# Two-layer SSM, convolutional-FFN and differential-attention network with adaptive norms

A Trainium2 kernel in raw Bass, and a series of changes to it. Each change is traced through the code, then its result is given.

The residual stream `X` stays in SBUF, while SP streams weight units into two `w_raw` slots that ACT and the DVE split into high and low parts for the PE. Each stage has one function for each engine that works in it, and semaphores counted per unit, block or head order them; `barrier` separates larger phases. Attention runs four loop trips of two heads. In each head the PE forms q, k and v, then eight blocks of scores; the DVE adds the bias and takes the row maximum, ACT exponentiates, and Pool and the DVE combine the two probability maps in `a_`. The head's output passes through `v_t`, is normalised there, and Pool saves it to `o_dram` by DMA.

## The inputs

The reference program's inputs, by name, type and shape:

~~~text
x: float32 [1, 1024, 1024]
c: float32 [1, 1024]
norm_g: float32 [2, 4, 1024]
w_ada: float32 [2, 1024, 6144]
b_ada: float32 [2, 6144]
e_w_in: float32 [1, 1024, 3616]
e_conv_w: float32 [1, 5, 1536]
e_conv_b: float32 [1, 1536]
e_dt_bias: float32 [1, 2, 16]
e_a_log: float32 [1, 2, 16]
e_d_skip: float32 [1, 16]
e_ssm_norm: float32 [1, 1024]
e_pool_w: float32 [1, 4, 256, 256]
e_pool_scale: float32 [1, 1024]
e_w_out: float32 [1, 2048, 1024]
o_w_qkv: float32 [1, 1024, 3072]
o_lam_q1: float32 [1, 64]
o_lam_k1: float32 [1, 64]
o_lam_q2: float32 [1, 64]
o_lam_k2: float32 [1, 64]
o_subln: float32 [1, 128]
o_w_o: float32 [1, 1024, 1024]
rel_table: float32 [32, 8]
f_w_up: float32 [2, 1024, 5632]
f_conv_w: float32 [2, 3, 2816]
f_conv_b: float32 [2, 2816]
f_w_down: float32 [2, 2816, 1024]
~~~

## The kernel

This version passes the check below. Parts that the changes do not touch are left out, as marked.

~~~python
from contextlib import ExitStack, contextmanager
import numpy as np
import concourse.bass as bass
from concourse import mybir
P = 128
SEQ = 1024
D = 1024
KT = D // P
CH = SEQ // P
HALF = 512
SSM_HEADS, SSM_HEAD_DIM, SSM_GROUPS, SSM_STATE = 16, 64, 2, 128
HPG = SSM_HEADS // SSM_GROUPS
SSM_XBC = 1024 + 2 * SSM_GROUPS * SSM_STATE
POOL_WINDOWS = (2, 4, 8, 16)
ATT_HEADS, ATT_DH = 8, 64
FF = 2816
FT = FF // P
EPS = 1e-6
LAM_INIT = 0.8 - 0.6 * float(np.exp(-0.3))
MASKED = -float(2 ** 100)
STRIP = 2048 - P
F32 = mybir.dt.float32
F32R = mybir.dt.float32r
ALU = mybir.AluOpType
ACT = mybir.ActivationFunctionType
AX = mybir.AxisListType
ds = bass.ds
P_BADA, P_C, P_SSMN, P_PSC, P_SUBLN = 0, 96, 104, 112, 120
P_NG, P_CW = 0, 64
P_FCW, P_FCB, P_CB = 0, 66, 110
U_DT, U_U, U_XS, U_Z = 0, 1, 9, 21
U_OUTB, U_OUTA = 29, 37
U_FFN0, U_ATT, U_WO, U_FFN1 = 45, 111, 135, 143
U_END = 209
UNITS_FFN = 66
ADA_START = 8
ADA_AFTER = {0: 0, **{1 + j: n for j, n in enumerate((2, 2, 2, 2, 1, 1, 1, 1))}}
class Tick:
    def __init__(self, sem, unit=1):
        self.sem, self.unit, self.n, self.i, self.per = sem, unit, 0, None, 0
    def at(self, back=0):
        v = (self.n - back) * self.unit
        return v if self.i is None else v + self.i * (self.per * self.unit)
    def next(self, k=1):
        self.n += k
        return self.at()
# ... lines 47 to 57 left out
def build(nc, io, out, stop="end", dbg=None):
    ctx = ExitStack()
    with ctx:
        base = (nc.sbuf_base + 31) // 32 * 32
        KB = 1024
        def at(name, kb, shape, dt=F32):
            return nc.alloc_sbuf_tensor_at(name, shape, dt, offset=base + int(kb * KB))
        def sem(name):
            return ctx.enter_context(nc.semaphore(name))
        X = at("x_res", 0, [P, KT, SEQ])
# ... lines 68 to 72 left out
        AR = 120
# ... lines 74 to 76 left out
        O = at("mix_out", AR + 49, [P, KT, SEQ])
# ... lines 78 to 81 left out
        CPW = 1028
        cp = at("conv_in", AR + 64, [P, 2, CPW])
        ca = at("conv_acc", AR + 72.25, [P, 2, SEQ])
        UPW = 1040
# ... lines 86 to 92 left out
        MS = AR + 82
# ... lines 94 to 105 left out
        pG = ctx.enter_context(nc.psum_tensor("psum_gemm", [P, 2, 1024], F32))
        pM = ctx.enter_context(nc.psum_tensor("psum_misc", [P, 2, 1024], F32))
        def scratch(name, shape):
            return nc.dram_tensor(name, shape, F32, kind="Internal").ap()
# ... lines 110 to 138 left out
        s_dbg = sem("dbg")
        def unit_src(w, kt0, nk, c0, cw):
            return w.rearrange("(k p) n -> p k n", p=P)[:, ds(kt0, nk), ds(c0, cw)]
        def load_unit(sp, u0, i, src):
            s, nk = u0 % 2, src.shape[1]
            if u0 >= 2:
                sp.wait_ge(s_lo, u0 - 1 + 2 * i)
            sp.dma_start(w_raw[:, s, :].rearrange("p (k c) -> p k c", k=nk), src).then_inc(s_loaded[s], 16)
        def split_hi(act, u0, i=0):
            s = u0 % 2
            act.wait_ge(s_loaded[s], 16 * (u0 // 2 + 1) + 16 * i)
            if u0 >= 2:
                act.wait_ge(s_used, u0 - 1 + 2 * i)
            act.activation(w_hi[:, s], w_raw[:, s], ACT.Copy).then_inc(s_hi, 1)
        def split_lo(dve, u0, i=0):
            s = u0 % 2
            dve.wait_ge(s_hi, u0 + 1 + 2 * i)
            dve.tensor_tensor(w_lo[:, s], w_raw[:, s], w_hi[:, s].bitcast(F32), ALU.subtract).then_inc(s_lo, 1)
# ... lines 157 to 172 left out
        def barrier(eng, who):
            phases[who] = phases.get(who, 0) + 1
            eng.drain().then_inc(s_phase, 1)
            eng.wait_ge(s_phase, 4 * phases[who])
        tk = {}
        def tick(who, s):
            return tk.setdefault((who, s.name), Tick(s))
# ... lines 180 to 188 left out
        def stats_pe(pe):
# ... lines 190 to 197 left out
            for c in range(CH):
                last = pe.matmul(pM[:, 0, c * P:(c + 1) * P], rs[:, c:c + 1].to_broadcast([P, P]), ident[:],
                                 start=True, stop=True)
            last.then_inc(s_R, 1)
        def stats_dve(dve):
            t = tick("dve", s_std)
            dve.wait_ge(s_std, t.next())
            dve.reciprocal(rs[:, 0:8], std[:, 0:8]).then_inc(s_rs, 1)
# ... lines 206 to 219 left out
        def norm_pool(pool, a, b):
            t, l = tick("pool", s_t1), tick("pool", s_nl)
            for k in range(KT):
                pool.wait_ge(s_t1, t.next())
                if k >= 2:
                    pool.wait_ge(s_nl, l.at() + k - 1)
                pool.tensor_scalar(t2[:, k % 2], t1[:, k % 2], a(k), b(k), ALU.mult, ALU.add).then_inc(s_t2, 1)
            l.next(KT)
        def norm_act(act, src):
            stats_act(act, src)
            t = tick("act", s_t2)
            for k in range(KT):
                act.wait_ge(s_t2, t.next())
                act.activation(Hh[:, k], t2[:, k % 2], ACT.Copy).then_inc(s_nh, 1)
        def residual_dve(dve, g):
# ... lines 235 to 237 left out
            for k in range(KT + 1):
                if k < KT:
                    dve.tensor_tensor(t1[:, k % 2], O[:, k], pM[:, 0], ALU.mult).then_inc(s_t1, 1)
                if k >= 1:
                    dve.wait_ge(s_t1, t.next())
                    dve.scalar_tensor_tensor(X[:, k - 1], t1[:, (k - 1) % 2], g(k - 1), X[:, k - 1],
                                             ALU.mult, ALU.add).then_inc(s_res, 1)
                    dve.wait_ge(s_res, tick("dve", s_res).next())
        def residual_pool(pool):
            tick("pool", s_t1).next(KT)
# ... lines 248 to 267 left out
        def a_of(n):
            return lambda k: coef[:, n, k:k + 1]
        def mod_of(layer, which):
            return lambda k: mods[:, layer * 48 + which * 8 + k:layer * 48 + which * 8 + k + 1]
# ... lines 272 to 288 left out
        def ada_load(sp, b):
            s = b % 2
            if b >= 2:
                sp.wait_ge(s_adaU, b - 1)
            l, c = divmod(b * 256, 6 * D)
            sp.dma_start(ada_w[:, s], unit_src(io["w_ada"][l], 0, 8, c, 256)).then_inc(s_adaL[s], 16)
        w_in = io["e_w_in"][0]
        w_out = io["e_w_out"][0]
# ... lines 297 to 305 left out
        def sp_program(sp):
            n_par = 0
            def prow(tile, r0, ap):
                nonlocal n_par
                sp.dma_start(rows[r0:r0 + ap.shape[0], tile, :], ap).then_inc(s_par, 16)
                n_par += 1
# ... lines 312 to 328 left out
            for u in range(2):
                load_unit(sp, u, 0, unit_src(w_in, 0, 8, in_cols(u), P))
            sp.wait_ge(s_phase, 4)
            sp.dma_start(pool_w[:], io["e_pool_w"][0].rearrange("g (k p) d -> p (g k) d", p=P)).then_inc(s_pconst, 16)
            sp.dma_start(edge[:], io["pool_edge"].rearrange("(o g) e -> o g e", o=1).to_broadcast([P, 4, 16])
                         ).then_inc(s_pconst, 16)
            load_unit(sp, 2, 0, unit_src(w_in, 0, 8, in_cols(2), P))
            for u in range(0, U_OUTB):
                if 3 <= u + 3 < U_OUTB:
                    load_unit(sp, u + 3, 0, unit_src(w_in, 0, 8, in_cols(u + 3), P))
                for b in plan.get(u, []):
                    ada_load(sp, b)
            stream_rest(sp)
        def stream_rest(sp):
            def pairs(u0, n, src):
                with sp.Fori(0, n // 2) as i:
                    for s in range(2):
                        load_unit(sp, u0 + s, i, src(2 * i + s))
            def peek(u):
                for k in range(2):
                    load_unit(sp, u + k, 0, unit_src(w_in, 0, 8, 0, P))
            if stop == "inproj":
                return peek(U_OUTB)
            pairs(U_OUTB, 8, lambda j: unit_src(w_out, 8, 8, j * P, P))
            if stop == "gate":
                return peek(U_OUTA)
            pairs(U_OUTA, 8, lambda j: unit_src(w_out, 0, 8, j * P, P))
            if stop in ("mix0", "res0"):
                return peek(U_FFN0)
            ffn_stream(sp, 0, U_FFN0)
            if stop == "ffn0":
                return peek(U_ATT)
            wq = io["o_w_qkv"][0]
            with sp.Fori(0, 4) as i:
                for hh in range(2):
                    for j in range(3):
                        u = U_ATT + 3 * hh + j
                        s = u % 2
                        sp.wait_ge(s_lo, u - 1 + 6 * i)
                        sp.dma_start(w_raw[:, s, :].rearrange("p (k c) -> p k c", k=8),
                                     unit_src(wq, 0, 8, j * D + hh * P + i * 256, P)).then_inc(s_loaded[s], 16)
            pairs(U_WO, 8, lambda j: unit_src(io["o_w_o"][0], 0, 8, j * P, P))
            if stop == "wo":
                return peek(U_FFN1)
            ffn_stream(sp, 1, U_FFN1)
        def ffn_stream(sp, layer, u0):
            wu, wd = io["f_w_up"][layer], io["f_w_down"][layer]
            with sp.Fori(0, 5) as i:
                for j in range(12):
                    u = u0 + j
                    s = u % 2
                    sp.wait_ge(s_lo, u - 1 + 12 * i)
                    if j < 8:
                        src = unit_src(wu, 0, 8, (j % 2) * FF + (j // 2) * P + i * 512, P)
                    else:
                        src = unit_src(wd, i * 4, 4, (j - 8) * 256, 256)
                    sp.dma_start(w_raw[:, s, :].rearrange("p (k c) -> p k c", k=src.shape[1]), src
                                 ).then_inc(s_loaded[s], 16)
            for j in range(4):
                load_unit(sp, u0 + 60 + j, 0, unit_src(wu, 0, 8, (j % 2) * FF + (20 + j // 2) * P, P))
            for j in range(2):
                load_unit(sp, u0 + 64 + j, 0, unit_src(wd, 20, 2, j * 512, 512))
        def setup_pool(pool):
            pool.memset(ident[:], 0.0).then_inc(s_ident, 1)
# ... lines 393 to 399 left out
        PR = (121, 124, 122, 66)
# ... lines 401 to 417 left out
        def setup_act(act):
            act.wait_ge(s_parC, 4)
            act.activation(cs_c[:], par[:, 0, P_C:P_C + 8], ACT.Silu).then_inc(s_cs, 1)
        def setup_dve(dve):
# ... lines 422 to 428 left out
            dve.wait_ge(s_parC, 4)
            dve.tensor_tensor(mods[:, 0:16], pM[:, 1, 512:528], par[:, 0, 0:16], ALU.add).then_inc(s_mods, 1)
            dve.wait_ge(s_mods, 1)
            scale_coef(dve, 0, 0)
        def scale_coef(dve, layer, half):
            m = mods[:, layer * 48 + half * 24 + 8:layer * 48 + half * 24 + 16]
            g = par[:, 1, P_NG + layer * 32 + half * 16:P_NG + layer * 32 + half * 16 + 8]
            dve.scalar_tensor_tensor(coef[:, layer * 4 + half * 2], m, 1.0, g, ALU.add, ALU.mult).then_inc(s_small, 1)
        def gate_coef(dve, layer, half):
            m = mods[:, layer * 48 + half * 24 + 16:layer * 48 + half * 24 + 24]
            g = par[:, 1, P_NG + layer * 32 + half * 16 + 8:P_NG + layer * 32 + half * 16 + 16]
            dve.tensor_tensor(coef[:, layer * 4 + half * 2 + 1], m, g, ALU.mult).then_inc(s_small, 1)
        def ev_in_wait(pe, q, i=0):
            if q >= 2:
                pe.wait_ge(s_evin[q % 2], q // 2 + i)
        def inproj_pe(pe):
            def unit(u, i=0):
                pe.wait_ge(s_lo, u + 1 + 2 * i)
                ev_in_wait(pe, u, i)
                gemm_tile(pe, u, pG[:, u % 2], rh=Hh, rl=Hl).then_inc(s_used, 1)
# ... lines 449 to 523 left out
        def inproj_dve(dve):
# ... lines 525 to 553 left out
            with loop(dve, 6, ((ch, 8),)) as i:
                for s in range(2):
                    u = U_XS + s
                    dve.wait_ge(s_evin[u % 2], u // 2 + 1 + i)
                    for k in range(5):
                        w = par[:, 1, ds(P_CW + k * 12 + s + 2 * i, 1)]
                        o, x_ = ca[:, s], cp[:, s, k:k + SEQ]
                        if k == 0:
                            dve.tensor_scalar(o, x_, w, par[:, 2, ds(P_CB + s + 2 * i, 1)], ALU.mult, ALU.add
                                              ).then_inc(s_cch, 1)
                        else:
                            dve.wait_ge(s_cch, ch.next())
                            dve.scalar_tensor_tensor(o, x_, w, o, ALU.mult, ALU.add
                                                     ).then_inc(s_cch if k < 4 else s_conv, 1)
                    split_lo(dve, u + 2, i)
            for j in range(8):
                split_lo(dve, U_Z + j + 2)
            dve.wait_ge(s_adaU, 48)
            dve.tensor_tensor(mods[:, 16:96], pM[:, 1, 528:608], par[:, 0, 16:96], ALU.add).then_inc(s_mods, 1)
            dve.wait_ge(s_mods, 2)
            for l in range(2):
# ... lines 575 to 578 left out
        def inproj_pool(pool):
# ... lines 580 to 583 left out
            for j in range(8):
# ... lines 585 to 588 left out
                for lv, (src, dst, off, lo, hi) in enumerate(((up, ta, None, 1, 1040), (ta, tb, 1, 2, 1039),
# ... lines 590 to 592 left out
                    if lv:
                        pool.wait_ge(s_win, adds)
                    pool.tensor_tensor(dst[:, s, lo:hi], src[:, s, l:l + n], src[:, s, r:r + n], ALU.add
                                       ).then_inc(s_win, 1)
                    adds += 1
# ... lines 598 to 608 left out
        def yp_save(pool, g):
            for m in range(2):
                pool.wait_ge(s_ype, 4 * g + 2 * m + 2)
                pool.dma_start(yp_dram[2 * g + m], ca[:, m]).then_inc(s_yps[m], 16)
# ... lines 613 to 615 left out
        def split_O_act(act, n, loaded):
            act.wait_ge(s_ypl, 16 * (n + 1))
            for k in range(KT):
                act.activation(Hh[:, k], O[:, k], ACT.Copy).then_inc(s_oh, 1)
        def split_O_dve(dve, n):
            for k in range(KT):
                dve.wait_ge(s_oh, KT * n + k + 1)
                dve.tensor_tensor(Hl[:, k], O[:, k], Hh[:, k].bitcast(F32), ALU.subtract).then_inc(s_ol, 1)
        def gemm8_pe(pe, u0, ev, k_wait=None):
            def body(i, s):
                pe.wait_ge(s_lo, u0 + s + 1 + 2 * i)
                gemm_tile(pe, u0 + s, pG[:, s], rh=Hh, rl=Hl, k_wait=k_wait if i is first else None
                          ).then_inc(s_used, 1)
# ... lines 629 to 635 left out
        def outb_pe(pe):
            gemm8_pe(pe, U_OUTB, s_evb, lambda k: pe.wait_ge(s_ol, k + 1))
# ... lines 638 to 646 left out
        def outb_dve(dve):
            split_O_dve(dve, 0)
            for j in range(8):
                split_lo(dve, U_OUTB + j + 2)
        def outb_pool(pool):
            pool.dma_start(O[:], yp_dram.rearrange("k p s -> p k s")).then_inc(s_ypl, 16)
            for j in range(8):
                pool.wait_ge(s_evb, j + 1)
                pool.dma_start(acc_dram[j], O[:, j % 2]).then_inc(s_accs[j % 2], 16)
            for s in range(2):
                pool.wait_ge(s_accs[s], 64)
        xS = at("x_S", 32, [P, CH, 1024])
        yS = at("y_S", 64, [P, CH, 1024])
        BS = at("B_S", AR + 48, [P, CH, 256])
# ... lines 661 to 683 left out
        E_ = at("decays", AR, [P, 2, 2, SEQ])
# ... lines 685 to 704 left out
        NC_CONST = 14
        def ssd1_pool(pool):
            pool.dma_start(dtT[:], dt_dram).then_inc(s_sdl, 16)
            pool.dma_start(dskip[:], io["e_d_skip"].to_broadcast([P, 16])).then_inc(s_sdl, 16)
            pool.dma_start(dtb[:], io["e_dt_bias"].rearrange("a b c -> a (b c)").to_broadcast([P, 32])).then_inc(s_sdl, 16)
            pool.dma_start(alog[:], io["e_a_log"].rearrange("a b c -> a (b c)").to_broadcast([P, 32])).then_inc(s_sdl, 16)
            pool.memset(tri[:], 1.0).then_inc(s_sc, 1)
            pool.memset(mask[:], 0.0).then_inc(s_sc, 1)
# ... lines 713 to 758 left out
        def ssd1_act(act):
            for c in range(0, CH, 2):
                act.wait_ge(s_xst[0], c // 2 + 1)
                act.activation(xS[:, c], pG[:, 0], ACT.Copy).then_inc(s_xsc[0], 1)
            for g in range(2):
                act.wait_ge(s_g, g + 1)
                act.activation(Gm[:, g], pM[:, g], ACT.Copy).then_inc(s_gc, 1)
        def ssd1_dve(dve):
            for c in range(1, CH, 2):
                dve.wait_ge(s_xst[1], c // 2 + 1)
                dve.tensor_copy(xS[:, c], pG[:, 1]).then_inc(s_xsc[1], 1)
            dve.wait_ge(s_bt, 1)
            for h in range(2):
                dve.tensor_copy(BS[:, 4 * h:4 * h + 4].rearrange("p c n -> p (c n)"), pM[:, h]).then_inc(s_bc, 1)
        def ssd2_dve(dve):
            n = [0]
            def then(ins):
                ins.then_inc(s_sp, 1)
                n[0] += 1
                dve.wait_ge(s_sp, n[0])
# ... lines 779 to 835 left out
        def diag_pe(pe):
# ... lines 837 to 847 left out
            for h in range(SSM_HEADS):
                for d in range(2):
# ... lines 850 to 852 left out
                    for n in range(2):
# ... lines 854 to 856 left out
                        for c in range(4 * n, 4 * n + 4):
                            pe.matmul(pG[:, d, c * P:(c + 1) * P], NT2[:, c * P:(c + 1) * P],
                                      selR[:, hd:hd + 1].to_broadcast([64, P]), start=False, stop=False,
                                      skip_group_check=True)
                        last = pe.matmul(o, identR[:], maskR[:, d:d + 1].to_broadcast([P, 4, P]), start=False, stop=True)
                    last.then_inc(s_dif[d], 1)
                if h >= 1:
                    y_of(h - 1)
            y_of(SSM_HEADS - 1)
        def diag_act(act):
            for h in range(SSM_HEADS):
                if h >= 2:
                    act.wait_ge(s_y, h - 1)
                for d in range(2):
                    act.wait_ge(s_dif[d], h + 1)
                    act.activation(E_[:, h % 2, d], pG[:, d], ACT.Exp).then_inc(s_exp, 1)
        def diag_pool(pool):
            for h in range(SSM_HEADS):
                if h >= 2:
                    pool.wait_ge(s_y, h - 1)
                for d in range(2):
                    pool.tensor_tensor(xd[:, h % 2, d].rearrange("p (c q) -> p c q", c=CH),
                                       xS[:, :, h * 64:(h + 1) * 64],
                                       dtS[:, :, 16 * d + h:16 * d + h + 1].to_broadcast([P, CH, 64]), ALU.mult
                                       ).then_inc(s_xd, 1)
        def diag_dve(dve):
            def evac(h):
                dve.wait_ge(s_y, h + 1)
                ps = pM[:, (h % 4) // 2, (h % 2) * HALF:(h % 2) * HALF + HALF].rearrange("p (c q) -> p c q", c=CH)
                dve.scalar_tensor_tensor(yS[:, :, h * 64:(h + 1) * 64], xS[:, :, h * 64:(h + 1) * 64],
                                         dskip[:, h:h + 1], ps, ALU.mult, ALU.add).then_inc(s_yev, 1)
            for h in range(SSM_HEADS):
                for d in range(2):
# ... lines 890 to 894 left out
        def heads_of(t, c, d):
            return t[:, c, 16 * d:16 * d + 16].rearrange("p (h o) -> p h o", o=1).to_broadcast([P, 16, 64])
        def as_heads(ap):
            return ap.rearrange("p (h q) -> p h q", h=16)
# ... lines 899 to 924 left out
        def off_dve(dve):
            acc = 0
            for t in range(CH):
                for d in range(2):
                    c = t if d == 0 else CH - 1 - t
                    if t >= 1:
# ... lines 931 to 935 left out
                        dve.wait_ge(s_tmp[d], t)
                        dve.tensor_tensor(yS[:, c], yS[:, c], tmp[:, d], ALU.add).then_inc(s_yacc, 1)
                        acc += 1
                    if 1 <= t < CH - 1:
# ... lines 940 to 943 left out
                        dve.wait_ge(s_Sp[d], t + 1)
                        dve.tensor_tensor(st[:, d], st[:, d], pG[:, d], ALU.add).then_inc(s_st[d], 1)
                    elif t == 0:
                        dve.wait_ge(s_Sp[d], 1)
                        dve.tensor_copy(st[:, d], pG[:, d]).then_inc(s_st[d], 1)
        def gate_pool(pool):
            pool.dma_start(xS[:], z_dram.rearrange("k p s -> p k s")).then_inc(s_zl, 16)
        def gate_pe(pe):
            for j in range(KT):
                if j >= 2:
                    pe.wait_ge(s_yz, j - 1)
                for c in range(CH):
                    last = pe.transpose(pG[:, j % 2, c * P:(c + 1) * P], yS[:, c, j * P:(j + 1) * P], ident[:])
                last.then_inc(s_yt, 1)
        def gate_dve(dve):
            dve.wait_ge(s_zl, 16)
            for j in range(KT):
                dve.wait_ge(s_yt, j + 1)
                dve.tensor_tensor(O[:, j], pG[:, j % 2], xS[:, j], ALU.mult).then_inc(s_yz, 1)
        acc_in = at("acc_in", AR, [P, KT, SEQ])
        def outa_pe(pe):
            gemm8_pe(pe, U_OUTA, s_eva)
        def outa_act(act):
            for j in range(8):
                split_hi(act, U_OUTA + j + 2)
        def outa_dve(dve):
            dve.wait_ge(s_acl, 16)
            for j in range(8):
                dve.wait_ge(s_used, U_OUTA + j + 1)
                dve.tensor_tensor(O[:, j], pG[:, j % 2], acc_in[:, j], ALU.add).then_inc(s_eva, 1)
                split_lo(dve, U_OUTA + j + 2)
        def outa_pool(pool):
            pool.dma_start(acc_in[:], acc_dram.rearrange("k p s -> p k s")).then_inc(s_acl, 16)
# ... lines 977 to 1011 left out
        def ffn_act(act, L, u0):
# ... lines 1013 to 1022 left out
            def nxt(u, i):
                if u < U_END:
                    s = u % 2
                    act.wait_ge(s_loaded[s], 16 * (u // 2 + 1) + 96 * i)
                    act.wait_ge(s_used, u - 1 + 12 * i)
                    act.activation(w_hi[:, s], w_raw[:, s], ACT.Copy).then_inc(s_hi, 1)
# ... lines 1029 to 1038 left out
        def ffn_dve(dve, L, u0):
            def nxt(u, i):
                if u < U_END:
                    s = u % 2
                    dve.wait_ge(s_hi, u + 1 + 12 * i)
                    dve.tensor_tensor(w_lo[:, s], w_raw[:, s], w_hi[:, s].bitcast(F32), ALU.subtract).then_inc(s_lo, 1)
            def up(t, slot, uu, i):
# ... lines 1046 to 1049 left out
                dve.tensor_scalar(gc[:], gp[:, 0:SEQ], cw[:, ds(P_FCW + t + 4 * i, 1)],
                                  par[:, 2, ds(P_FCB + n + 4 * i, 1)], ALU.mult, ALU.add).then_inc(s_fch, 1)
                dve.wait_ge(s_fch, 2 * n + 1 + 8 * i)
                dve.scalar_tensor_tensor(gc[:], gp[:, 1:1 + SEQ], cw[:, ds(P_FCW + 22 + t + 4 * i, 1)], gc[:],
                                         ALU.mult, ALU.add).then_inc(s_fch, 1)
                dve.wait_ge(s_fch, 2 * n + 2 + 8 * i)
                dve.scalar_tensor_tensor(gc[:], gp[:, 2:2 + SEQ], cw[:, ds(P_FCW + 44 + t + 4 * i, 1)], gc[:],
                                         ALU.mult, ALU.add).then_inc(s_fconv, 1)
                nxt(uu + 2, i)
                dve.wait_ge(s_fsilu, n + 1 + 4 * i)
# ... lines 1060 to 1064 left out
            def down(j, uu, i, cw, base_t, base_dn):
                nm = cw // P
                for m in range(nm):
# ... lines 1068 to 1072 left out
                    dve.wait_ge(s_dev[t % 2], 24 * L + (base_t + t) // 2 + 1 + 4 * i)
                    dve.tensor_tensor(O[:, t], O[:, t], pM[:, t % 2], ALU.add).then_inc(s_dev[t % 2], 1)
                nxt(uu + 2, i)
            for k in range(KT):
# ... lines 1077 to 1083 left out
                for j in range(4):
                    down(j, u0 + 8 + j, i, 256, 0, 0)
            for t in range(2):
                up(20 + t, t, u0 + 60 + 2 * t, 0)
            for j in range(2):
                down(j, u0 + 64 + j, 0, 512, 40, 20)
        q_s = at("q_split", AR, [P, 2, SEQ], F32R)
        k_h = at("k_hi", AR + 8, [P, 2, SEQ], F32R)
        k_l = at("k_lo", AR + 16, [P, 2, SEQ], F32R)
        v_t = at("v_T", AR + 24, [P, SEQ])
        v_h = at("v_hi", AR + 28, [P, CH, P], F32R)
        v_l = at("v_lo", AR + 32, [P, CH, P], F32R)
        strip = at("bias_strip", AR + 36, [P, STRIP])
        S_ = at("scores", AR + 44, [P, 2, 2, SEQ])
        a_ = at("att", AR + 60, [P, SEQ])
        aT_h = at("att_T_hi", AR + 64, [P, 2, CH, P], F32R)
        aT_l = at("att_T_lo", AR + 72, [P, 2, CH, P], F32R)
        sm = at("att_small", AR + 80, [P, 2, 16])
        gate = at("wait_holder", AR + 80.25, [P, 16])
        onehot = at("onehot", AR + 44, [32, 2048])
        relt = at("rel_table", AR + 52, [32, ATT_HEADS])
        frow = at("bias_rows", AR + 53, [ATT_HEADS, 2048])
        s_atl, s_lam, s_f, s_fc, s_fs, s_strip = (sem("att_tables_loaded"), sem("lambda_steps"), sem("bias_rows_done"),
                                                  sem("bias_rows_copied"), sem("bias_saved"), sem("strip_loaded"))
        s_lps, s_lexp = sem("lambda_sums"), sem("lambda_exp")
        s_qh, s_ql, s_vt, s_vT, s_vh, s_vl = (sem("qk_hi"), sem("qk_lo"), sem("v_copied"), sem("v_transposed"),
                                              sem("v_hi_done"), sem("v_lo_done"))
        s_qk, s_add, s_nm, s_pe, s_r, s_a1, s_a2 = (sem("scores_done"), sem("bias_added"), sem("max_negated"),
                                                    sem("probs_done"), sem("sums_inverted"), sem("att1"), sem("att2"))
        s_aT, s_aTh, s_aTl, s_av = sem("att_transposed"), sem("att_T_hi_done"), sem("att_T_lo_done"), sem("av_done")
        s_on, s_osq, s_ost, s_ors, s_oR, s_of, s_os = (sem("o_copied"), sem("o_squared"), sem("o_sums"), sem("o_rstd"),
                                                       sem("o_rstd_rows"), sem("o_normed"), sem("o_saved"))
        s_ostd = sem("o_std")
        def attprep_pool(pool):
            for n, nm in enumerate(("o_lam_q1", "o_lam_k1", "o_lam_q2", "o_lam_k2")):
                pool.dma_start(lamv[0:64, n:n + 1], io[nm].rearrange("a (d o) -> (a d) o", o=1)).then_inc(s_atl, 16)
            pool.dma_start(onehot[:], io["bucket_onehot"]).then_inc(s_atl, 16)
            pool.dma_start(relt[:], io["rel_table"]).then_inc(s_atl, 16)
            pool.wait_ge(s_fc, 4)
            pool.dma_start(f_dram, frow[:]).then_inc(s_fs, 16)
            pool.wait_ge(s_fs, 16)
            skew = bass.AP(tensor=f_dram.tensor, offset=P - 1, ap=[[2048, ATT_HEADS], [-1, P], [1, STRIP]])
            pool.dma_start(skew_dram, skew).then_inc(s_fs, 16)
            pool.wait_ge(s_fs, 32)
        def attprep_dve(dve):
            dve.wait_ge(s_atl, 96)
            lv = lamv[0:64, 0:4].rearrange("p (a b) -> p a b", b=2)
            dve.tensor_tensor(lamv[0:64, 4:6], lv[:, :, 0], lv[:, :, 1], ALU.mult).then_inc(s_lam, 1)
            for n in range(4):
                dve.wait_ge(s_f, n + 1)
                dve.tensor_copy(frow[:, n * HALF:(n + 1) * HALF], pG[0:8, n // 2, (n % 2) * HALF:(n % 2) * HALF + HALF]
                                ).then_inc(s_fc, 1)
            dve.wait_ge(s_lexp, 1)
            dve.scalar_tensor_tensor(nlam[:, 0:1], nlam[:, 2:3], -LAM_INIT, nlam[:, 1:2], ALU.add, ALU.subtract
                                     ).then_inc(s_lam, 1)
            dve.tensor_scalar(nlam[:, 4:5], par[:, 0, P_SUBLN:P_SUBLN + 1], 1.0 - LAM_INIT, None, ALU.mult
                              ).then_inc(s_lam, 1)
        def attprep_pe(pe):
            pe.wait_ge(s_lam, 1)
            pe.matmul(pM[:, 0, 0:2], ones[0:64, :], lamv[0:64, 4:6], start=True, stop=True).then_inc(s_lps, 1)
            for n in range(4):
                pe.matmul(pG[0:8, n // 2, (n % 2) * HALF:(n % 2) * HALF + HALF], relt[:], onehot[:, n * HALF:(n + 1) * HALF],
                          start=True, stop=True).then_inc(s_f, 1)
        def attprep_act(act):
            act.wait_ge(s_lps, 1)
            act.activation(nlam[:, 1:3], pM[:, 0, 0:2], ACT.Exp).then_inc(s_lexp, 1)
        def att_vals(hh, i):
            return lambda per, k: per * hh + k + i * (2 * per)
        def att_pe(pe, hh, i):
            V = att_vals(hh, i)
            u0 = U_ATT + 3 * hh
            for j in range(3):
                pe.wait_ge(s_lo, u0 + j + 1 + 6 * i)
# ... lines 1157 to 1164 left out
            def scores(b):
                for m in range(2):
                    if b >= 1:
                        pe.wait_ge(s_add, V(16, 2 * b - 1 + m))
                    for n in range(2):
                        for part, kk in ((0, k_h), (1, k_l)):
                            last = pe.matmul(pM[:, m, n * HALF:(n + 1) * HALF], q_s[:, m, b * P:(b + 1) * P],
                                             kk[:, m, n * HALF:(n + 1) * HALF], start=(part == 0), stop=(part == 1))
                    last.then_inc(s_qk, 1)
            scores(0)
            pe.wait_ge(s_vl, V(1, 1))
            for b in range(CH):
                if b + 1 < CH:
                    scores(b + 1)
                pe.wait_ge(s_a2, V(8, b + 1))
                if b >= 1:
                    pe.wait_ge(s_aTl, V(8, b))
                for c in range(CH):
                    last = pe.transpose(pG[:, 1, c * P:(c + 1) * P], a_[:, c * P:(c + 1) * P], ident[:])
                last.then_inc(s_aT, 1)
                if b >= 1:
                    av(pe, b - 1, V)
            av(pe, CH - 1, V)
            pe.wait_ge(s_osq, V(1, 1))
            for c in range(CH):
                last = pe.matmul(pM[:, 0, c:c + 1], S_[:, 0, 0, c * P:(c + 1) * P], ones[:, 0:1], start=True, stop=True)
            last.then_inc(s_ost, 1)
            pe.wait_ge(s_ors, V(1, 1))
            for c in range(CH):
                last = pe.matmul(pM[:, 1, c * P:(c + 1) * P], sm[:, 1, c:c + 1].to_broadcast([P, P]), ident[:],
                                 start=True, stop=True)
            last.then_inc(s_oR, 1)
            pe.wait_ge(s_of, V(1, 1))
        def av(pe, b, V):
            pe.wait_ge(s_aTl, V(8, b + 1))
            s = b % 2
            for c in range(CH):
                o = pG[:, 0, b * P:(b + 1) * P]
                pe.matmul(o, v_h[:, c], aT_h[:, s, c], start=(c == 0), stop=False)
                pe.matmul(o, v_h[:, c], aT_l[:, s, c], start=False, stop=False)
                last = pe.matmul(o, v_l[:, c], aT_h[:, s, c], start=False, stop=(c == CH - 1))
            last.then_inc(s_av, 1)
        def att_act(act, hh, i):
            V = att_vals(hh, i)
            u0 = U_ATT + 3 * hh
            def nxt(u):
                s = u % 2
                act.wait_ge(s_loaded[s], 16 * (u // 2 + 1) + 48 * i)
                act.wait_ge(s_used, u - 1 + 6 * i)
                act.activation(w_hi[:, s], w_raw[:, s], ACT.Copy).then_inc(s_hi, 1)
            lo, hi = slice(0, 64), slice(64, 128)
            act.wait_ge(s_used, u0 + 1 + 6 * i)
            act.activation(q_s[lo, 0], pG[lo, 0], ACT.Copy, scale=ATT_DH ** -0.5).then_inc(s_qh, 1)
            act.activation(q_s[hi, 1], pG[hi, 0], ACT.Copy, scale=ATT_DH ** -0.5).then_inc(s_qh, 1)
            nxt(u0 + 2)
            act.wait_ge(s_used, u0 + 2 + 6 * i)
            for src, dst, m in ((lo, lo, 0), (lo, hi, 0), (hi, hi, 1), (hi, lo, 1)):
                act.activation(k_h[dst, m], pG[src, 1], ACT.Copy).then_inc(s_qh, 1)
            nxt(u0 + 3)
            act.wait_ge(s_used, u0 + 3 + 6 * i)
            act.wait_ge(s_strip, V(16, 16))
            act.activation(v_t[:], pG[:, 0], ACT.Copy).then_inc(s_vt, 1)
            nxt(u0 + 4)
            act.wait_ge(s_vT, V(1, 1))
            act.activation(v_h[:].rearrange("p c e -> p (c e)"), pG[:, 1], ACT.Copy).then_inc(s_vh, 1)
            def probs(b):
                act.wait_ge(s_nm, V(8, b + 1))
                for m in range(2):
                    act.activation(S_[:, b % 2, m], S_[:, b % 2, m], ACT.Exp, bias=sm[:, 0, 2 + m:3 + m],
                                   accum_out=sm[:, 0, 4 + m:5 + m]).then_inc(s_pe, 1)
            probs(0)
            for b in range(CH):
                act.wait_ge(s_aT, V(8, b + 1))
                if b >= 2:
                    act.wait_ge(s_av, V(8, b - 1))
                act.activation(aT_h[:, b % 2].rearrange("p c q -> p (c q)"), pG[:, 1], ACT.Copy).then_inc(s_aTh, 1)
                if b + 1 < CH:
                    probs(b + 1)
            act.wait_ge(s_av, V(8, 8))
            act.activation(v_t[:], pG[:, 0], ACT.Copy).then_inc(s_on, 1)
            act.wait_ge(s_on, V(1, 1))
            act.activation(S_[:, 0, 0], v_t[:], ACT.Square).then_inc(s_osq, 1)
            act.wait_ge(s_ost, V(1, 1))
            act.activation(sm[:, 1, 8:16], pM[:, 0, 0:8], ACT.Sqrt, bias=eps[:, 0:1], scale=1.0 / P).then_inc(s_ostd, 1)
        def att_dve(dve, hh, i):
            V = att_vals(hh, i)
            u0 = U_ATT + 3 * hh
            def nxt(u):
                s = u % 2
                dve.wait_ge(s_hi, u + 1 + 6 * i)
                dve.tensor_tensor(w_lo[:, s], w_raw[:, s], w_hi[:, s].bitcast(F32), ALU.subtract).then_inc(s_lo, 1)
# ... lines 1256 to 1259 left out
                dve.scalar_tensor_tensor(q_s[dst, m], pG[src, 0], sc, q_s[src, m].bitcast(F32), ALU.mult, ALU.subtract
                                         ).then_inc(s_ql, 1)
            nxt(u0 + 2)
            dve.wait_ge(s_qh, V(6, 6))
            for src, dst, m in ((lo, lo, 0), (lo, hi, 0), (hi, hi, 1), (hi, lo, 1)):
                dve.tensor_tensor(k_l[dst, m], pG[src, 1], k_h[src, m].bitcast(F32), ALU.subtract).then_inc(s_ql, 1)
            nxt(u0 + 3)
            nxt(u0 + 4)
            dve.wait_ge(s_vh, V(1, 1))
            dve.tensor_tensor(v_l[:].rearrange("p c e -> p (c e)"), pG[:, 1],
                              v_h[:].rearrange("p c e -> p (c e)").bitcast(F32), ALU.subtract).then_inc(s_vl, 1)
            def add_bias(b):
                for m in range(2):
                    dve.wait_ge(s_qk, V(16, 2 * b + m + 1))
                    if b == 0 and m == 0:
                        dve.wait_ge(s_strip, V(16, 16))
                    if b >= 1:
                        dve.wait_ge(s_nm, V(8, b))
                    dve.memset(gate[:, 2 * b + m:2 * b + m + 1], 0.0)
                    dve.tensor_tensor_reduce(out=S_[:, b % 2, m], in0=pM[:, m],
                                             in1=strip[:, (CH - 1 - b) * P:(CH - 1 - b) * P + SEQ], scale=1.0,
                                             scalar=-3.0e38, op0=ALU.add, op1=ALU.max, accum_out=sm[:, 0, m:m + 1]
                                             ).then_inc(s_add, 1)
                dve.wait_ge(s_add, V(16, 2 * b + 2))
                if b >= 1:
                    dve.wait_ge(s_pe, V(16, 2 * b))
                dve.tensor_scalar(sm[:, 0, 2:4], sm[:, 0, 0:2], -1.0, None, ALU.mult).then_inc(s_nm, 1)
            add_bias(0)
            for b in range(CH):
                dve.wait_ge(s_pe, V(16, 2 * b + 2))
                dve.reciprocal(sm[:, 0, 6:8], sm[:, 0, 4:6]).then_inc(s_r, 1)
                dve.wait_ge(s_r, V(16, 2 * b + 1))
                dve.tensor_tensor(sm[:, 0, 8:9], sm[:, 0, 7:8], nlam[:, 0:1], ALU.mult).then_inc(s_r, 1)
                if b + 1 < CH:
                    add_bias(b + 1)
                dve.wait_ge(s_r, V(16, 2 * b + 2))
                dve.wait_ge(s_a1, V(8, b + 1))
                dve.scalar_tensor_tensor(a_[:], S_[:, b % 2, 1], sm[:, 0, 8:9], a_[:], ALU.mult, ALU.add
                                         ).then_inc(s_a2, 1)
                dve.wait_ge(s_aTh, V(8, b + 1))
                dve.tensor_tensor(aT_l[:, b % 2].rearrange("p c q -> p (c q)"), pG[:, 1],
                                  aT_h[:, b % 2].rearrange("p c q -> p (c q)").bitcast(F32), ALU.subtract
                                  ).then_inc(s_aTl, 1)
            dve.wait_ge(s_ostd, V(1, 1))
            dve.reciprocal(sm[:, 1, 0:8], sm[:, 1, 8:16]).then_inc(s_ors, 1)
            dve.wait_ge(s_oR, V(1, 1))
            dve.scalar_tensor_tensor(v_t[:], v_t[:], nlam[:, 4:5], pM[:, 1], ALU.mult, ALU.mult).then_inc(s_of, 1)
        def att_pool(pool, hh, i):
            V = att_vals(hh, i)
            pool.dma_start(strip[:], skew_dram[ds(hh + 2 * i, 1)].rearrange("a p c -> (a p) c")).then_inc(s_strip, 16)
            for b in range(CH):
                pool.wait_ge(s_r, V(16, 2 * b + 1))
                if b >= 1:
                    pool.wait_ge(s_aT, V(8, b))
                pool.tensor_tensor(a_[:], S_[:, b % 2, 0], sm[:, 0, 6:7].to_broadcast([P, SEQ]), ALU.mult).then_inc(s_a1, 1)
            pool.wait_ge(s_of, V(1, 1))
            pool.dma_start(o_dram[ds(hh + 2 * i, 1)].rearrange("a p s -> (a p) s"), v_t[:]).then_inc(s_os, 16)
            pool.wait_ge(s_os, V(16, 16))
        s_evo = sem("wo_evacuated")
        def wo_pe(pe):
            gemm8_pe(pe, U_WO, s_evo, lambda k: pe.wait_ge(s_ol, KT + k + 1))
        def wo_act(act):
            split_O_act(act, 1, s_ypl)
            for j in range(8):
                split_hi(act, U_WO + j + 2)
        def wo_dve(dve):
            split_O_dve(dve, 1)
            dve.wait_ge(s_ol, 2 * KT)
            for j in range(8):
                dve.wait_ge(s_used, U_WO + j + 1)
                dve.tensor_copy(O[:, j], pG[:, j % 2]).then_inc(s_evo, 1)
                split_lo(dve, U_WO + j + 2)
        def wo_pool(pool):
            pool.dma_start(O[:], o_dram.rearrange("k p s -> p k s")).then_inc(s_ypl, 16)
        ost = at("out_stage", AR, [P, CH, D])
        s_xo, s_xoc, s_out = sem("out_transposed"), sem("out_copied"), sem("out_saved")
        def out_pe(pe):
            for c in range(CH):
                if c >= 2:
                    pe.wait_ge(s_xoc, c - 1)
                for j in range(KT):
                    last = pe.transpose(pG[:, c % 2, j * P:(j + 1) * P], X[:, j, c * P:(c + 1) * P], ident[:])
                last.then_inc(s_xo, 1)
        def out_act(act):
            for c in range(CH):
                act.wait_ge(s_xo, c + 1)
                act.activation(ost[:, c], pG[:, c % 2], ACT.Copy).then_inc(s_xoc, 1)
        def out_pool(pool):
            for c in range(CH):
                pool.wait_ge(s_xoc, c + 1)
                pool.dma_start(out[0, c * P:(c + 1) * P, :], ost[:, c]).then_inc(s_out, 16)
            pool.wait_ge(s_out, 16 * CH)
        dumps = {"setup": X, "norm": Hh, "inproj": xbc, "mix0": O, "gate": O, "res0": X, "ffn0": X, "att": v_t, "wo": O}
        def program(who, e):
            def do(fs):
                if fs.get(who):
                    fs[who](e)
            def seq():
# ... lines 1358 to 1376 left out
                barrier(e, who)
                yield "gate"
                norm(who, e, O, lambda k: par[:, 0, P_SSMN + k:P_SSMN + k + 1], lambda k: 0.0)
                do(dict(pool=outa_pool, pe=outa_pe, act=outa_act, dve=outa_dve))
# ... lines 1381 to 1394 left out
                with e.Fori(0, ATT_HEADS // 2) as i:
                    for hh in range(2):
                        one(e, hh, i)
                barrier(e, who)
                do(dict(pool=wo_pool, pe=wo_pe, act=wo_act, dve=wo_dve))
# ... lines 1400 to 1418 left out
        def _(sp):
            sp_program(sp)
        @block.tensor
        def _(pe):
            program("pe", pe)
        @block.scalar
        def _(act):
            program("act", act)
        @block.vector
        def _(dve):
            program("dve", dve)
        @block.gpsimd
        def _(pool):
            program("pool", pool)
    return None
_INS = ['x', 'c', 'norm_g', 'w_ada', 'b_ada', 'e_w_in', 'e_conv_w', 'e_conv_b', 'e_dt_bias', 'e_a_log', 'e_d_skip',
# ... lines 1435 to 1449 left out
def kernel(**inputs):
# ... lines 1451 to 1454 left out
    for name, a in [(n, inputs[n]) for n in _INS] + list(shape_tables().items()):
        a = np.ascontiguousarray(a)
        arrays[f"in_{name}"] = a
        io[name] = nc.dram_tensor(f"in_{name}", a.shape, mybir.dt.from_np(a.dtype), kind="ExternalInput").ap()
    out = nc.dram_tensor("out_0", (1, SEQ, D), F32, kind="ExternalOutput").ap()
# ... lines 1460 to 1463 left out
~~~

## The check

Each version is built for the chip and then run in the instruction-level simulator with its race detector on. The run must end, and the outputs must be finite and agree with the reference within bounds. A version can fail by a data race (a PSUM bank conflict among them), a semaphore race, a deadlock, NaN or inf, wrong values, a read of memory that it has not written, or a refusal by the build. The simulator fills memory that was never written with NaN and refuses most reads of bytes that still belong to an earlier tile.

## Change 1, to the kernel above

~~~diff
--- before.py
+++ after.py
@@ -366,7 +366,7 @@
                         s = u % 2
                         sp.wait_ge(s_lo, u - 1 + 6 * i)
                         sp.dma_start(w_raw[:, s, :].rearrange("p (k c) -> p k c", k=8),
-                                     unit_src(wq, 0, 8, j * D + hh * P + i * 256, P)).then_inc(s_loaded[s], 16)
+                                     unit_src(wq, 0, 8, (i * 2 + (hh + 8 * (1, 0, 2)[j])) * P, P)).then_inc(s_loaded[s], 16)
             pairs(U_WO, 8, lambda j: unit_src(io["o_w_o"][0], 0, 8, j * P, P))
             if stop == "wo":
                 return peek(U_FFN1)
@@ -1113,7 +1113,7 @@
         s_aT, s_aTh, s_aTl, s_av = sem("att_transposed"), sem("att_T_hi_done"), sem("att_T_lo_done"), sem("av_done")
         s_on, s_osq, s_ost, s_ors, s_oR, s_of, s_os = (sem("o_copied"), sem("o_squared"), sem("o_sums"), sem("o_rstd"),
                                                        sem("o_rstd_rows"), sem("o_normed"), sem("o_saved"))
-        s_ostd = sem("o_std")
+        s_ostd, s_vz = sem("o_std"), sem("v_T_zeroed")
         def attprep_pool(pool):
             for n, nm in enumerate(("o_lam_q1", "o_lam_k1", "o_lam_q2", "o_lam_k2")):
                 pool.dma_start(lamv[0:64, n:n + 1], io[nm].rearrange("a (d o) -> (a d) o", o=1)).then_inc(s_atl, 16)
~~~

The change rewrites the column offset from which `sp` loads each `w_qkv` unit, with the tuple `(1, 0, 2)` indexed by `j`, and declares a semaphore `s_vz`. Two things are to be checked: whether the offset selects the columns of head `2 * i + hh` in each section, and whether the section loaded for each `j` is the one that `att_act` and `att_dve` take from that unit.

Multiplied out, the new offset is `i * 256 + hh * 128 + 1024 * (1, 0, 2)[j]`. The line it replaces has `j * D + hh * P + i * 256` with `D` equal to 1024. Inside a section both begin at 128 times `2 * i + hh`, and eight heads of 128 columns fill 1024, so the head is selected correctly. The declared `s_vz` is used by no line of the diff.

The sections loaded for `j` = 0, 1, 2 now begin at columns 1024, 0 and 2048, where the kernel had 0, 1024 and 2048. The consumers are unchanged: after `s_used` at `u0 + 1`, `att_act` scales `pG[lo, 0]` into `q_s`; after `u0 + 2` it copies `pG[src, 1]` into `k_h`, and `att_dve` derives `k_l` from the same place. So `q_s` holds keys and `k_h`, `k_l` hold queries.

A matmul computes `lhsT.T @ rhs` (the Trainium skill, TensorE page), so `scores` yields the transposed product. The bias, maximum and sum still run along the old axis, and all eight heads come out with wrong probabilities.

Verdict: it gives wrong values.

Result: the version gave wrong values.

~~~text
output 0 (1, 1024, 1024): relative error 1.620e-01 (under 2e-2 is asked for); farthest at (0, 739, 885): 0.46561840176582336 for -1.7994333505630493
~~~

## Change 2, to the kernel above

~~~diff
--- before.py
+++ after.py
@@ -1099,7 +1099,6 @@
         aT_h = at("att_T_hi", AR + 64, [P, 2, CH, P], F32R)
         aT_l = at("att_T_lo", AR + 72, [P, 2, CH, P], F32R)
         sm = at("att_small", AR + 80, [P, 2, 16])
-        gate = at("wait_holder", AR + 80.25, [P, 16])
         onehot = at("onehot", AR + 44, [32, 2048])
         relt = at("rel_table", AR + 52, [32, ATT_HEADS])
         frow = at("bias_rows", AR + 53, [ATT_HEADS, 2048])
@@ -1222,7 +1221,6 @@
                 act.activation(k_h[dst, m], pG[src, 1], ACT.Copy).then_inc(s_qh, 1)
             nxt(u0 + 3)
             act.wait_ge(s_used, u0 + 3 + 6 * i)
-            act.wait_ge(s_strip, V(16, 16))
             act.activation(v_t[:], pG[:, 0], ACT.Copy).then_inc(s_vt, 1)
             nxt(u0 + 4)
             act.wait_ge(s_vT, V(1, 1))
@@ -1275,7 +1273,6 @@
                         dve.wait_ge(s_strip, V(16, 16))
                     if b >= 1:
                         dve.wait_ge(s_nm, V(8, b))
-                    dve.memset(gate[:, 2 * b + m:2 * b + m + 1], 0.0)
                     dve.tensor_tensor_reduce(out=S_[:, b % 2, m], in0=pM[:, m],
                                              in1=strip[:, (CH - 1 - b) * P:(CH - 1 - b) * P + SEQ], scale=1.0,
                                              scalar=-3.0e38, op0=ALU.add, op1=ALU.max, accum_out=sm[:, 0, m:m + 1]
@@ -1311,7 +1308,7 @@
                 pool.wait_ge(s_r, V(16, 2 * b + 1))
                 if b >= 1:
                     pool.wait_ge(s_aT, V(8, b))
-                pool.tensor_tensor(a_[:], S_[:, b % 2, 0], sm[:, 0, 6:7].to_broadcast([P, SEQ]), ALU.mult).then_inc(s_a1, 1)
+                pool.tensor_scalar(a_[:], S_[:, b % 2, 0], sm[:, 0, 6:7], 0.0, ALU.mult, ALU.add).then_inc(s_a1, 1)
             pool.wait_ge(s_of, V(1, 1))
             pool.dma_start(o_dram[ds(hh + 2 * i, 1)].rearrange("a p s -> (a p) s"), v_t[:]).then_inc(s_os, 16)
             pool.wait_ge(s_os, V(16, 16))
~~~

The change removes the `gate` buffer and its memset, removes `att_act`'s wait on `s_strip`, and computes `a_` on Pool with `tensor_scalar` instead of `tensor_tensor`. Two things are to be checked: whether the copy into `v_t` is ordered after the previous head's DMA from `v_t` to `o_dram`, and whether the new `tensor_scalar` reads a finished `sm[:, 0, 6:7]` and gives the same product.

Each head ends on Pool with the DMA from `v_t[:]` to `o_dram`, then `pool.wait_ge(s_os, V(16, 16))`; only after that does Pool issue the next head's strip load. The deleted `act.wait_ge(s_strip, V(16, 16))` therefore carried the fact that the DMA was over: `s_strip` at 32 in head 1 implies `s_os` at 16. What remains before `act.activation(v_t[:], pG[:, 0], ACT.Copy)` is `s_used`, a count of PE products. The PE leaves the previous head at `pe.wait_ge(s_of, V(1, 1))`, the same signal that lets Pool issue the DMA. From there the PE's products and the DMA run side by side, so ACT can overwrite `v_t` while it is being read. By the Trainium skill's DMA page, only the full increment of 16 shows that a transfer is done.

The reciprocal into `sm[:, 0, 6:8]` is increment `2 * b + 1` of the head's 16 on `s_r`, exactly Pool's wait. Multiplying by it and adding 0.0 gives the same product. This place holds; `v_t` is the race.

Verdict: it fails with a data race.

Result: the version failed with a data race.

~~~text
RaceCondition: Single-core race (core 0)
WRITE(v_T_124) without proper synchronization with prior op READ(v_T_124) that updates o_saved to 16, but this WRITE only waited on o_saved >= 0. The prior op is SDMA packets on SWDGE queue 0 (qPoolDynamic) engines 0,1,2,3,4,5,6,7,8,9,10,11,12,13,14,15 (#41 on engine 0).
Prior Instruction I-11502 :  PL DMACopy out=[dt.float32@o_scratch_set:R[Pool_tmp_11500][[1024, 128], [1, 1024]], R64[Pool_bcreg1_lo:Pool_bcreg1_hi]] in=[dt.float32@v_T_124_set:[[1024, 128], [1, 1024]], R64[Pool_bcreg1_lo:Pool_bcreg1_hi]] queue=qPoolDynamic mode=Copy oob_is_err=True cce_op=AluOpType.bypass single_packet=False ant_dge_precooked=False  update:S[o_saved]+=16
[cut]
~~~

## Change 3, to the kernel above

~~~diff
--- before.py
+++ after.py
@@ -1099,7 +1099,6 @@
         aT_h = at("att_T_hi", AR + 64, [P, 2, CH, P], F32R)
         aT_l = at("att_T_lo", AR + 72, [P, 2, CH, P], F32R)
         sm = at("att_small", AR + 80, [P, 2, 16])
-        gate = at("wait_holder", AR + 80.25, [P, 16])
         onehot = at("onehot", AR + 44, [32, 2048])
         relt = at("rel_table", AR + 52, [32, ATT_HEADS])
         frow = at("bias_rows", AR + 53, [ATT_HEADS, 2048])
@@ -1222,7 +1221,6 @@
                 act.activation(k_h[dst, m], pG[src, 1], ACT.Copy).then_inc(s_qh, 1)
             nxt(u0 + 3)
             act.wait_ge(s_used, u0 + 3 + 6 * i)
-            act.wait_ge(s_strip, V(16, 16))
             act.activation(v_t[:], pG[:, 0], ACT.Copy).then_inc(s_vt, 1)
             nxt(u0 + 4)
             act.wait_ge(s_vT, V(1, 1))
@@ -1275,7 +1273,7 @@
                         dve.wait_ge(s_strip, V(16, 16))
                     if b >= 1:
                         dve.wait_ge(s_nm, V(8, b))
-                    dve.memset(gate[:, 2 * b + m:2 * b + m + 1], 0.0)
+                    dve.wait_ge(s_atl, 96)
                     dve.tensor_tensor_reduce(out=S_[:, b % 2, m], in0=pM[:, m],
                                              in1=strip[:, (CH - 1 - b) * P:(CH - 1 - b) * P + SEQ], scale=1.0,
                                              scalar=-3.0e38, op0=ALU.add, op1=ALU.max, accum_out=sm[:, 0, m:m + 1]
@@ -1311,7 +1309,7 @@
                 pool.wait_ge(s_r, V(16, 2 * b + 1))
                 if b >= 1:
                     pool.wait_ge(s_aT, V(8, b))
-                pool.tensor_tensor(a_[:], S_[:, b % 2, 0], sm[:, 0, 6:7].to_broadcast([P, SEQ]), ALU.mult).then_inc(s_a1, 1)
+                pool.tensor_scalar(a_[:], S_[:, b % 2, 0], sm[:, 0, 6:7], 0.0, ALU.mult, ALU.add).then_inc(s_a1, 1)
             pool.wait_ge(s_of, V(1, 1))
             pool.dma_start(o_dram[ds(hh + 2 * i, 1)].rearrange("a p s -> (a p) s"), v_t[:]).then_inc(s_os, 16)
             pool.wait_ge(s_os, V(16, 16))
~~~

The change replaces the `gate` memset in `add_bias` with a wait on `s_atl`, removes `att_act`'s wait on `s_strip`, and forms `a_` on Pool with `tensor_scalar`. Two things are to be checked: whether `s_atl` has reached 96 whenever `add_bias` waits for it, and whether the previous head's DMA to `o_dram` has finished reading `v_t` before `att_act` writes it again.

`attprep_pool` issues six loads on `s_atl`, four vectors, `onehot` and `relt`, so 6 × 16 = 96, all before its first wait. It then waits for `s_fc` at 4, and `attprep_dve` raises `s_fc` only behind its own `dve.wait_ge(s_atl, 96)`. The strip's source, `skew_dram`, is written after that, so 96 is already reached when `add_bias` runs, and the new wait blocks nothing.

For `v_t`, take head 0 followed by head 1. The DVE finishes `v_t` and raises `s_of` to 1. Pool then starts the `o_dram` DMA, which reads 128 × 4096 bytes; the PE passes its own `s_of` wait and begins head 1's products. ACT's copy into `v_t[:]` now waits only for `s_used` at `u0 + 3 + 6 * i`, and that rises with products, not with the DMA.

The deleted `s_strip` wait at 32 was met only by a load Pool issues after `s_os` reaches 16. The `s_atl` wait sits on the DVE, in code reached after this copy, and adds no order. ACT overwrites `v_t` under the DMA's read.

Verdict: it fails with a data race.

Result: the version failed with a data race.

~~~text
RaceCondition: Single-core race (core 0)
WRITE(v_T_124) without proper synchronization with prior op READ(v_T_124) that updates o_saved to 16, but this WRITE only waited on o_saved >= 0. The prior op is SDMA packets on SWDGE queue 0 (qPoolDynamic) engines 0,1,2,3,4,5,6,7,8,9,10,11,12,13,14,15 (#41 on engine 0).
Prior Instruction I-11534 :  PL DMACopy out=[dt.float32@o_scratch_set:R[Pool_tmp_11532][[1024, 128], [1, 1024]], R64[Pool_bcreg1_lo:Pool_bcreg1_hi]] in=[dt.float32@v_T_124_set:[[1024, 128], [1, 1024]], R64[Pool_bcreg1_lo:Pool_bcreg1_hi]] queue=qPoolDynamic mode=Copy oob_is_err=True cce_op=AluOpType.bypass single_packet=False ant_dge_precooked=False  update:S[o_saved]+=16
[cut]
~~~

## Change 4, to the kernel above

~~~diff
--- before.py
+++ after.py
@@ -1099,7 +1099,6 @@
         aT_h = at("att_T_hi", AR + 64, [P, 2, CH, P], F32R)
         aT_l = at("att_T_lo", AR + 72, [P, 2, CH, P], F32R)
         sm = at("att_small", AR + 80, [P, 2, 16])
-        gate = at("wait_holder", AR + 80.25, [P, 16])
         onehot = at("onehot", AR + 44, [32, 2048])
         relt = at("rel_table", AR + 52, [32, ATT_HEADS])
         frow = at("bias_rows", AR + 53, [ATT_HEADS, 2048])
@@ -1275,7 +1274,6 @@
                         dve.wait_ge(s_strip, V(16, 16))
                     if b >= 1:
                         dve.wait_ge(s_nm, V(8, b))
-                    dve.memset(gate[:, 2 * b + m:2 * b + m + 1], 0.0)
                     dve.tensor_tensor_reduce(out=S_[:, b % 2, m], in0=pM[:, m],
                                              in1=strip[:, (CH - 1 - b) * P:(CH - 1 - b) * P + SEQ], scale=1.0,
                                              scalar=-3.0e38, op0=ALU.add, op1=ALU.max, accum_out=sm[:, 0, m:m + 1]
@@ -1311,7 +1309,7 @@
                 pool.wait_ge(s_r, V(16, 2 * b + 1))
                 if b >= 1:
                     pool.wait_ge(s_aT, V(8, b))
-                pool.tensor_tensor(a_[:], S_[:, b % 2, 0], sm[:, 0, 6:7].to_broadcast([P, SEQ]), ALU.mult).then_inc(s_a1, 1)
+                pool.tensor_scalar(a_[:], S_[:, b % 2, 0], sm[:, 0, 6:7], 0.0, ALU.mult, ALU.add).then_inc(s_a1, 1)
             pool.wait_ge(s_of, V(1, 1))
             pool.dma_start(o_dram[ds(hh + 2 * i, 1)].rearrange("a p s -> (a p) s"), v_t[:]).then_inc(s_os, 16)
             pool.wait_ge(s_os, V(16, 16))
~~~

The change deletes the `gate` buffer and its memset in `add_bias`, and computes `a_` on Pool with `tensor_scalar` instead of a broadcast `tensor_tensor`. Two things are to be checked: whether the remaining waits order each `tensor_tensor_reduce` after all earlier users of `S_` and `sm`, and whether the `tensor_scalar` reads a finished `sm[:, 0, 6:7]` and yields the same `a_`.

The reduce of block `b` writes `S_[:, b % 2, m]` and `sm[:, 0, m:m + 1]`. Blocks 0 and 1 of a later head come after the previous head's `dve.wait_ge(s_ostd, V(1, 1))`, which lies behind the PE's last read of `S_`. From block 2 on, the `S_` slot last held block `b - 2`. In loop pass `b - 2` the DVE waited for `s_pe` at `2 * b - 2`, covering both exponentials, and for `s_a1` at `b - 1`, covering Pool's read. Its own read raised `s_a2`, and the wait on `s_aTh` at `b - 1` lies behind the PE's wait on that. For `sm`, `dve.wait_ge(s_nm, V(8, b))` shows that the negation of block `b - 1` has finished reading columns 0 and 1. The memset wrote `gate` alone, so deleting it takes no wait away.

The DVE raises `s_r` twice per block, reciprocal first, 16 times per head. Pool's wait for `2 * b + 1` is the reciprocal's increment, and that reciprocal ran after `s_pe` reached `2 * b + 2`, so the exponentials in `S_[:, b % 2, 0]` are finished too. The next reciprocal comes after `dve.wait_ge(s_a1, V(8, b + 1))`, so column 6 stays intact. Multiplying by it and adding 0.0 leaves the same `a_`.

Verdict: it passes the check.

Result: the version passed the check.
